# A change to a kernel

A Trainium2 kernel in Tile. Each change is traced through the code before it is run; then its result is given, and at the end why.

## The inputs

From the reference program:

~~~python
D_MODEL = 1024
BATCH = 1
SEQ = 1024
DEPTH = 2
N_META = 16
D_MIX = 1024
FOURIER_HEADS = 4
FOURIER_HEAD_DIM = 64
D_FOURIER = FOURIER_HEADS * FOURIER_HEAD_DIM
POOL_WINDOWS = (2, 4, 8, 16)
N_POOL_GROUPS = 4
POOL_GROUP_DIM = 64
D_POOL = N_POOL_GROUPS * POOL_GROUP_DIM
MLA_HEADS = 4
QK_NOPE_DIM = 128
QK_ROPE_DIM = 64
V_HEAD_DIM = 128
D_ATTN = MLA_HEADS * V_HEAD_DIM
Q_LORA_RANK = 384
KV_LORA_RANK = 256
ROPE_THETA = 10000.0
QUERY_BLOCK = 128
NORM_EPS = 1e-6
IN_SIZES = (D_FOURIER, D_FOURIER, D_POOL, D_POOL, Q_LORA_RANK, KV_LORA_RANK, QK_ROPE_DIM, D_ATTN)
D_IN = 2 * D_FOURIER + 2 * D_POOL + Q_LORA_RANK + KV_LORA_RANK + QK_ROPE_DIM + D_ATTN
DEPTH_2 = 1
PLE_DIM = 256
N_BRANCHES = 4
BRANCH_WIDTH = D_MODEL // 4
HEAD_DIM = 64
N_HEADS = BRANCH_WIDTH // HEAD_DIM
S5_GROUP_CH = 16
S5_GROUPS = BRANCH_WIDTH // S5_GROUP_CH
S5_STATE = 64
RWKV_DECAY_LORA = 64
RWKV_AAA_LORA = 64
RWKV_GATE_LORA = 128
D_FF = 4 * D_MODEL
QBLOCK = 128
LN_EPS = 1e-5
def setup_inputs(seed=0):
    out = dict(first_inputs(seed))
    for name, value in second_inputs(seed + 1).items():
        if name != "x":
            out[name + "_2"] = value
    return out
def setup_inputs(seed=0):
    import zlib
    import numpy as np
    out = dict(_drawn_inputs(seed))
    spreads = {}
    factors = {'q_norm_w': 3.501, 'kv_norm_w': 2.747}
    for name, (base, spread) in spreads.items():
        noise = np.random.default_rng([zlib.crc32(name.encode()), seed]).standard_normal(out[name].shape)
        drawn = base * np.exp(spread * noise) if base else spread * noise
        out[name] = __import__('jax').numpy.asarray(drawn.astype(out[name].dtype))
    for name, factor in factors.items():
        out[name] = (out[name] * factor).astype(out[name].dtype)
    return out
~~~

## The kernel

This version passes the check below. Parts that the changes do not touch are left out, as marked.

~~~python
import math
from contextlib import ExitStack, contextmanager
import numpy as np
import concourse.bacc as bacc
import concourse.bass as bass
import concourse.tile as tile
from concourse import bass_utils, mybir
from concourse.masks import make_identity
from concourse._compat import with_exitstack
F32 = mybir.dt.float32
F32R = mybir.dt.float32r
AF = mybir.ActivationFunctionType
ALU = mybir.AluOpType
AX = mybir.AxisListType
PSUM = bass.MemoryType.PSUM
DRAM = bass.MemoryType.DRAM
P = 128
# ... lines 18 to 23 left out
TCHUNK = [(0, 512), (512, 512)]
KT = 116
# ... lines 26 to 32 stand in the diff
NWEIGHT = 6
NLOAD = 2
class Core:
    def __init__(self, ctx, tc):
        self.tc = tc
        self.nc = tc.nc
        self.pool = ctx.enter_context(tc.tile_pool(name="slots", bufs=NSLOT))
        self.cp = ctx.enter_context(tc.tile_pool(name="consts", bufs=1))
        self.psum = ctx.enter_context(tc.tile_pool(name="banks", bufs=8, space=PSUM))
        self.dr = ctx.enter_context(tc.tile_pool(name="spill", bufs=1, space=DRAM))
        self.n = 0
        self.filler, self.debt = None, 0.0
        nc = self.nc
        self.ident = self.cp.tile([P, P], F32, name="ident")
        make_identity(nc, self.ident)
        self.ones = self.cp.tile([P, P], F32, name="ones")
        nc.vector.memset(self.ones, 1.0)
        self.eps = {}
        for v in (1e-6, 1e-5, 64e-5, 0.0):
            self.eps[v] = self.cp.tile([P, 1], F32, name=self.nm("eps"))
            nc.vector.memset(self.eps[v], v)
    @contextmanager
    def phase(self, name):
        old = self.cp
        with self.tc.tile_pool(name=name, bufs=1) as self.cp:
            yield
        self.cp = old
    def nm(self, s):
        self.n += 1
        return f"{s}_{self.n}"
    def slot(self, s, dt=F32):
        return self.pool.tile([P, W], dt, tag="s", name=self.nm(s), bufs=NSLOT)
    def temp(self, s, dt=F32):
        return self.pool.tile([P, W], dt, tag="t", name=self.nm(s), bufs=NTEMP)
    def side(self, s, dt=F32):
        return self.pool.tile([P, W], dt, tag="l", name=self.nm(s), bufs=NLOAD)
    def bank(self, s):
        return self.psum.tile([P, 512], F32, tag="b", name=self.nm(s), bufs=8)
    def load(self, s, ap):
        t = self.side(s)
        self.nc.sync.dma_start(out=t[:, : ap.shape[-1]], in_=ap)
        return t
    def feed(self, us):
        self.debt += us
        while self.filler is not None and self.debt > 0:
            t = next(self.filler, None)
            if t is None:
                self.filler = None
            else:
# ... lines 82 to 87 stand in the diff
        nc.vector.tensor_tensor(lo, src, hi.bitcast(F32), ALU.subtract)
    def split_new(self, s, src, n, new=None):
        new = new or self.slot
        hi = new(s + "h", F32R)
        lo = new(s + "l", F32R)
        self.split(hi[:, :n], lo[:, :n], src[:, :n])
        return hi, lo
    def weight(self, s, ap):
        part, k, m = ap.shape
        n = k * m
        new = lambda x, dt: self.pool.tile([P, 1040], dt, tag="w", name=self.nm(x), bufs=NWEIGHT)
        raw, hi, lo = new(s, F32), new(s + "h", F32R), new(s + "l", F32R)
        self.nc.sync.dma_start(out=raw[:part, :n].rearrange("p (k m) -> p k m", k=k), in_=ap)
        self.split(hi[:part, :n], lo[:part, :n], raw[:part, :n])
        return (
            hi[:part, :n].rearrange("p (k m) -> p k m", k=k),
            lo[:part, :n].rearrange("p (k m) -> p k m", k=k),
        )
    def mm3(self, out, a, b, start, stop):
        mm = self.nc.tensor.matmul
        mm(out, a[0], b[0], start=start, stop=False)
        mm(out, a[0], b[1], start=False, stop=False)
        mm(out, a[1], b[0], start=False, stop=stop)
    def proj(self, w, x, chunks, evac, off=0):
        wh, wl = w
        for c, (lo, n) in enumerate(chunks):
# ... lines 114 to 131 left out
    def squares(self, tiles, n, off=0):
        nc = self.nc
        acc = None
        for t in tiles:
            sq = self.temp("sq")
# ... lines 137 to 142 left out
    def inv_root(self, dst, acc, n, d, eps, floor=None, heads=None):
        nc = self.nc
        e = 1 if heads is None else 2
        m = P if n % P == 0 else KT
        nt = n // m
        r = self.cp.tile([P, 2 * 9], F32, tag="ir", name=self.nm("ir"), bufs=2)
        ps = self.bank("ms")
        for j in range(nt):
            rhs = self.ones[:, 0:1] if heads is None else heads
            nc.tensor.matmul(ps[:m, j * e : (j + 1) * e], acc[:, j * m : (j + 1) * m], rhs, start=True, stop=True)
        nc.scalar.activation(r[:m, : nt * e], ps[:m, : nt * e], AF.Sqrt, bias=self.eps[eps][:m], scale=1.0 / d)
# ... lines 154 to 167 stand in the diff
    def __init__(self, c, a, l):
        self.c, self.a = c, a
        nc = c.nc
        cs = c.temp("fcs")
        nc.sync.dma_start(out=cs[:, :256], in_=a["fourier_cs"])
        nc.sync.dma_start(out=cs[:, 256:512].rearrange("p (t m) -> p t m", t=2), in_=a["fourier_w"][l])
        self.cw = c.cp.tile([P, 512], F32, name=c.nm("fcw"), tag="fcw")
# ... lines 175 to 203 left out
    def finish(self, gate):
        c, nc, a = self.c, self.c.nc, self.a
        y = [c.temp("fy") for t in range(2)]
        for par in range(2):
# ... lines 208 to 227 left out
            for t in range(2):
# ... lines 229 to 243 left out
                yt = y[t]
# ... lines 245 to 304 left out
        def evac(i, lo, n, ps, g=g, t=t):
# ... lines 306 to 316 left out
class Mla:
    SCALE = (128 + 64) ** -0.5
# ... lines 319 to 345 left out
        scale = self.SCALE
# ... lines 347 to 397 left out
        new = c.slot if h % 2 == 0 else c.side
        kh, kl = new("kh", F32R), new("kl", F32R)
        out[h] = (kh, kl)
        for lo, n in NCHUNK:
# ... lines 402 to 412 left out
        mx = c.cp.tile([P, 8], F32, name=c.nm("mx"), tag="mx", bufs=12)
        parts = []
        for x, (lo, m) in enumerate(NCHUNK):
# ... lines 416 to 435 left out
        gn = sum(n for _, n in grp)
        g0 = grp[0][0]
# ... lines 438 to 440 left out
        ps = c.bank("rb")
        x = 0
        for (_, n), (p, mx) in zip(grp, tiles):
# ... lines 444 to 447 left out
        po = None
        def transposes(b):
            kts = list(range(b * kb, min(9, (b + 1) * kb)))
            if kts[0] % per == 0:
                pts["hl"] = (c.temp("pth", F32R), c.temp("ptl", F32R))
            hi, lo = pts["hl"]
            pt = c.bank("pt")
            x = 0
            for kt in kts:
                for (q0, n), (p, mx) in zip(grp, tiles):
                    nc.tensor.transpose(pt[:KT, x : x + n], p[:n, kt * KT : (kt + 1) * KT], c.ident[:n, :n])
                    x += n
            o = (kts[0] % per) * gn
            c.split(hi[:KT, o : o + x], lo[:KT, o : o + x], pt[:KT, :x])
            for j, kt in enumerate(kts):
                pts[kt] = (hi[:KT, o + j * gn : o + (j + 1) * gn], lo[:KT, o + j * gn : o + (j + 1) * gn])
        def product(b):
            for kt in range(b * kb, min(9, (b + 1) * kb)):
                vh, vl = vt[kt]
                vs = slice((h % 2) * P, (h % 2) * P + P)
                c.mm3(po[:, :gn], (vh[:, vs], vl[:, vs]), pts.pop(kt), kt == 0, kt == 8)
        nb = -(-9 // kb)
# ... lines 470 to 480 left out
    def attend(self, gate, late):
        ks, vts = {}, {0: [], 1: []}
        self.queries()
        for _ in self.keys(0, ks):
            pass
        for _ in self.values(0, vts[0]):
            pass
        lag = 3
        work, waiting = [], []
        slot = 0
        credit = 0.0
        for h in range(4):
            for gi, grp in enumerate(self.groups):
# ... lines 494 to 503 left out
                for q0, n in grp:
                    for _ in self.scores(h, ks[h], q0, n, tiles):
                        slot += 1
                        while waiting and waiting[0][0] <= slot:
                            work.append(waiting.pop(0)[1])
# ... lines 509 to 517 left out
                waiting.append((slot + lag, self.output(h, vts[h // 2], grp, tiles, gate[h])))
# ... lines 519 to 521 left out
        for g in work + [w for _, w in waiting]:
            for _ in g:
                pass
def first_half(c, a, vec, pconst):
# ... lines 526 to 528 left out
    for l in range(2):
# ... lines 530 to 533 left out
        hx = []
# ... lines 535 to 566 left out
        def project(f, silu=False, w=None):
            w = w or c.weight("wi", a["w_in"][l, f])
            t = c.slot("u")
            def evac(i, lo, n, ps):
                nc.vector.tensor_tensor(t[:, lo : lo + n], ps, r[:, lo : lo + n], ALU.mult)
                if silu:
                    nc.scalar.activation(t[:, lo : lo + n], t[:, lo : lo + n], AF.Silu)
            if w in ws:
                return t, evac
            c.proj(w, hx, NCHUNK, evac)
            return t
        at = Mla(c, a, l, last)
# ... lines 579 to 592 left out
        fg = [project(10 + f, True) for f in range(2)]
        py = [pool_prep(c, t, project(2 + t), pconst) for t in range(2)]
# ... lines 595 to 605 left out
        gate = [project(14 + f, True) for f in range(4)]
        del hx
        lo0, n0, chunks = (0, LP, NCHUNK) if not last else (NM, 1024, TCHUNK)
        mx = [None] * 8
# ... lines 610 to 643 left out
    fw = vec[:, 16:24]
# ... lines 645 to 648 left out
def attn_consts(c, a):
    t = c.cp.tile([P, 896], F32R, name="attn_const")
    c.nc.gpsimd.dma_start(out=t, in_=a["attn_const"])
    return {
        "mask_fox": t[:, 0:128],
        "mask_sb": t[:, 128:256],
        "identr": t[:, 256:384],
        "sel": t[:, 384:896],
        "ones": c.ones,
    }
class Heads:
    def __init__(self, c, project, wv, h, fox, consts, f_bias=None):
        self.c, self.fox, self.k = c, fox, consts
# ... lines 662 to 682 left out
        self.project = project
    def pair(self, p):
        c, nc = self.c, self.c.nc
        half = (slice(0, 64), slice(64, 128))
        qs = [c.slot("qa", F32R) for _ in range(2)]
        ks = [c.slot("ka", F32R) for _ in range(2)]
# ... lines 689 to 708 left out
    def forget(self, ff, bias):
# ... lines 710 to 720 left out
        nc.scalar.activation(e, e, AF.Exp, scale=-1.0)
        nc.vector.tensor_scalar(u, e, 1.0, None, ALU.add)
        nc.scalar.activation(l, u, AF.Ln)
        nc.vector.scalar_tensor_tensor(u, u, -1.0, e, ALU.add, ALU.subtract)
        nc.vector.tensor_tensor(l, l, u, ALU.subtract)
        nc.vector.scalar_tensor_tensor(x, x, 0.0, l, ALU.min, ALU.subtract)
        nc.vector.tensor_tensor_scan(e, self.k["ones"][:4, 0:1].to_broadcast([4, n]), x, 0.0, ALU.mult, ALU.add)
        c2 = c.slot("c2", F32R)
        nc.vector.memset(c2[:, :n].bitcast(F32), 0.0)
# ... lines 730 to 742 stand in the diff
            nc.tensor.matmul(o, qa[:, qs], ka[:, ks], start=True, stop=False)
            if lo + m == n:
                mk = self.k["mask_fox" if self.fox else "mask_sb"]
                nc.tensor.matmul(o[:, m - P :], self.k["identr"], mk, start=False, stop=False)
# ... lines 747 to 788 stand in the diff
                pts["hl"] = (c.temp("pth", F32R), c.temp("ptl", F32R))
            hi, lo = pts["hl"]
            pt = c.bank("pt")
            x = 0
# ... lines 793 to 804 stand in the diff
                vs = slice(h * 64, h * 64 + 64)
                ps = po[:64, q0:gn]
# ... lines 807 to 840 stand in the diff
    nc.sync.dma_start(out=t[:, :896], in_=a["rwkv_const"])
    names = ("m_strict", "m_incl", "m_16", "m_32", "bdmask")
    k = {n: t[:, i * P : (i + 1) * P] for i, n in enumerate(names)}
    k.update(bd64=k["bdmask"], eye16=t[:, 640:896])
    return k
class Rwkv:
    DEC = math.exp(-0.5)
    def __init__(self, c, a, project, vec, consts):
        self.c, self.a, self.project, self.vec, self.k = c, a, project, vec, consts
        nc = c.nc
        self.wa2 = c.cp.tile([P, 512], F32, name="wa2")
# ... lines 852 to 859 stand in the diff
        nc.vector.memset(t[:, 0:1], 0.0)
        def evac(i, lo, n, ps):
            nc.scalar.copy(t[:, 1 + lo : 1 + lo + n], ps)
        self.project(f, evac)
        nc.vector.tensor_tensor(d[:, :1024], t[:, 0:1024], t[:, 1:1025], ALU.subtract)
        nc.vector.scalar_tensor_tensor(
            x[:, :1024], d[:, :1024], self.vec["mu"][:, j : j + 1], t[:, 1:1025], ALU.mult, ALU.add
        )
        return x
    def headsum(self, src, evac):
        c, nc = self.c, self.c.nc
        for lo in (0, 512):
            ps = c.bank("hs")
            nc.tensor.matmul(ps, self.k["bd64"], src[:, lo : lo + 512], start=True, stop=True)
            evac(slice(lo, lo + 512), ps)
    def prepare(self, p):
# ... lines 876 to 882 stand in the diff
            ps = c.bank("lw")
            nc.tensor.matmul(ps, self.wa2[0:64, p * P : p * P + P], self.wa[0:64, t], start=True, stop=True)
            nc.scalar.activation(cs[:, t], ps, AF.Sigmoid, bias=col("w0"))
# ... lines 886 to 912 stand in the diff
        self.headsum(pr, lambda t, ps: nc.vector.tensor_tensor(bonus[:, t], ps, v[:, t], ALU.mult))
        bt, kt = c.slot("bt"), c.slot("kt")
        nc.gpsimd.tensor_tensor(al[:, T], al[:, T], kk[:, T], ALU.mult)
        nc.vector.tensor_tensor(bt[:, T], al[:, T], e2[:, T], ALU.mult)
        nc.vector.tensor_tensor(kt[:, T], k[:, T], e2[:, T], ALU.mult)
        ar = [c.slot("ar") for _ in range(2)]
# ... lines 919 to 960 left out
    def half(self, p, i, z, y):
        c, nc, K = self.c, self.c.nc, self.k
        t0 = i * 512
# ... lines 964 to 968 left out
        for rows, uo, ro in ((bt, ut, mr), (kt, ku, kr)):
            for b2 in range(2):
# ... lines 971 to 980 left out
                for e in range(2):
                    v = ps[e].rearrange("p (b j t) -> p b j t", b=2, j=2)
                    for j, (o, mk) in enumerate(((uo, "m_strict"), (ro, "m_incl"))):
                        nc.vector.tensor_tensor(
                            m4(o, P)[:, 2 * b2 : 2 * b2 + 2, e, :],
                            v[:, :, j, :],
# ... lines 987 to 992 stand in the diff
        ch = lambda x: x.rearrange("p (c t) -> p c t", t=64)
        bk = c.temp("bk")
        nc.vector.tensor_tensor(ch(bk[:, 0:512]), ch(bt[:, t0 : t0 + 512]), lam, ALU.mult)
        nc.vector.tensor_tensor(ch(bk[:, 512:1024]), ch(kt[:, t0 : t0 + 512]), lam, ALU.mult)
        rhs = c.temp("rhs")
        def tokens(src, dst):
            ps = c.bank("tt")
# ... lines 1000 to 1011 left out
        ps = c.bank("kv")
# ... lines 1013 to 1017 left out
        for e in range(2):
            nc.scalar.copy(m4(rhs, P)[:, :, e, he[1 - e]], v[:, :, e, :])
        n16, n32, xt, w = c.temp("n16"), c.temp("n32"), c.temp("xt"), c.temp("w")
        q4 = lambda x: x.rearrange("p (m t) -> p m t", m=4)
        def by4(mm, evac):
            for g in range(2):
                ps = c.bank("x")
                for j in range(4):
# ... lines 1026 to 1031 stand in the diff
        mul = lambda x, yy: lambda o, s: nc.tensor.matmul(o, x[:, s], yy[:, s], start=True, stop=True)
# ... lines 1033 to 1038 stand in the diff
        by4(mul(xt, w), lambda t, ps: nc.vector.tensor_tensor(x2[:, t], ps, xd[:, t], ALU.add))
        by4(mul(w, xt), add(xt))
# ... lines 1041 to 1047 left out
        pr, py = c.bank("pr"), c.bank("py")
# ... lines 1049 to 1055 left out
        q = lambda x: x.rearrange("p (b t) -> p b t", b=4)
# ... lines 1057 to 1062 stand in the diff
                for e in range(2):
# ... lines 1064 to 1070 left out
            nc.vector.tensor_tensor(
                q4(gt[:, par * 512 : par * 512 + 512]), q4(ps), K["bdmask"].unsqueeze(1).to_broadcast([P, 4, P]), ALU.mult
# ... lines 1073 to 1078 stand in the diff
                rows = he[par]
                o = ps[he[e], 0:64]
                f = slice(b * P + e * 64, b * P + e * 64 + 64)
                nc.tensor.matmul(
                    o, vb[rows, 512 + f.start : 512 + f.stop], a6[rows, b, e, he[1 - e]], start=True, stop=False
                )
                nc.tensor.matmul(o, kb[rows, f], vb[rows, f], start=False, stop=z is None)
            nz = c.cp.tile([P, 64], F32, name=c.nm("z"), tag="z", bufs=4)
# ... lines 1087 to 1102 left out
        nc.vector.tensor_tensor(y[:, t0 + s : t0 + 512], py[:, s:512], ry[:, 512 + s : 1024], ALU.add)
        return z
    def norm(self, p, y):
        c, nc, vec = self.c, self.c.nc, self.vec
        T = slice(0, 1024)
        col = lambda n: vec[n][:, p : p + 1]
# ... lines 1109 to 1118 stand in the diff
            t = slice(lo, lo + 512)
            ps = c.bank("g2")
# ... lines 1121 to 1129 stand in the diff
                k = 2 * p + i
                self.dgather = c.dr.tile([8, 8, 16, 16], F32, name=f"dg{k}")
                self.dscatter = c.dr.tile([8, 8, 16, 16], F32, name=f"ds{k}")
                z = self.half(p, i, z, y)
            self.norm(p, y)
            out(p, y)
class S5:
    T = 128
# ... lines 1138 to 1146 left out
    def parameters(self):
# ... lines 1148 to 1155 left out
        dt, mag, ang, k, si, co = (next(w) for _ in range(6))
# ... lines 1157 to 1162 left out
        for part in TURN:
# ... lines 1164 to 1166 left out
        nc.scalar.activation(co, ang, AF.Sin, scale=0.5)
        TT(co, co, co, ALU.mult)
        v.tensor_scalar(co, co, -2.0, 1.0, ALU.mult, ALU.add)
        nr, li, den, t1, fre, fim = (next(w) for _ in range(6))
# ... lines 1171 to 1189 left out
        cc = c.slot("s5c")
        nc.scalar.copy(cc[:, 0:256], bc[:, 512:768])
        nc.scalar.activation(cc[:, 256:512], bc[:, 768:1024], AF.Copy, scale=-1.0)
        self.cc = cc
# ... lines 1194 to 1202 left out
        self.bz = [c.slot("s5z") for _ in range(2)]
        ps = c.bank("s5t")
        for x in range(4):
            nc.tensor.transpose(ps[:, x * P : (x + 1) * P], bb[:, x * P : (x + 1) * P], c.ident)
        for r in range(2):
            g.memset(self.bz[r][:, :1024], 0.0)
            for s in range(2):
                for j in range(4):
                    rows = slice(32 * j, 32 * j + 32)
# ... lines 1212 to 1214 left out
        T = self.T
# ... lines 1216 to 1218 left out
        C, S, M, X = tv(cosT), tv(sinT), tv(magT), tv(tm)
# ... lines 1220 to 1222 left out
        while n < T:
            b = lambda x: x[:, :, n - 1 : n].to_broadcast([P, 8, n])
            lo, hi, th = slice(0, n), slice(n, 2 * n), slice(0, n)
            TT(C[:, :, hi], C[:, :, lo], b(C), ALU.mult)
            TT(X[:, :, th], S[:, :, lo], b(S), ALU.mult)
            TT(C[:, :, hi], C[:, :, hi], X[:, :, th], ALU.subtract)
            TT(S[:, :, hi], S[:, :, lo], b(C), ALU.mult)
            TT(X[:, :, th], C[:, :, lo], b(S), ALU.mult)
            TT(S[:, :, hi], S[:, :, hi], X[:, :, th], ALU.add)
            n *= 2
# ... lines 1233 to 1300 stand in the diff
            nc.scalar.activation(y[s][:, :1024], y[s][:, :1024], AF.Gelu_apprx_tanh)
        yx = [c.split_new("yg", y[s], 1024, c.temp) for s in range(2)]
        for s in range(2):
            w = c.weight("glu", self.a["s5_glu"][s])
            sg = c.temp("sg")
            def evac(i, lo, n, ps):
                t = slice(lo, lo + n)
# ... lines 1308 to 1313 stand in the diff
    hx = [c.split_new("x", x2[k], 1024) for k in range(8)]
    del x2[:]
# ... lines 1316 to 1352 stand in the diff
        for p in range(2):
# ... lines 1354 to 1360 stand in the diff
            t = merged[f] if first else c.slot("mt")
# ... lines 1362 to 1364 left out
            c.proj(c.weight("wb", a["w_branch"][n, f]), yx, TCHUNK, evac)
            if not first:
                nc.gpsimd.tensor_tensor(merged[f][:, T], merged[f][:, T], t[:, T], ALU.add)
    mx = []
# ... lines 1369 to 1385 left out
    hx = []
# ... lines 1387 to 1435 left out
def layer_norm(c, ts, g, b):
    nc = c.nc
    for lo in (0, 512):
        t = slice(lo, lo + 512)
        ps = c.bank("lm")
# ... lines 1441 to 1443 left out
        for f in range(8):
            nc.vector.scalar_tensor_tensor(ts[f][:, t], ps, -1.0 / 1024, ts[f][:, t], ALU.mult, ALU.add)
            sq = c.temp("lsq")
# ... lines 1447 to 1475 left out
def first_constants():
# ... lines 1477 to 1486 left out
    hi, lo = _round12(tab)
# ... lines 1488 to 1491 left out
    cs = np.zeros((P, 256))
# ... lines 1493 to 1538 left out
    st = lambda f: np.stack([f(l) for l in range(2)])
# ... lines 1540 to 1556 left out
    fox = np.where(i[None, :] <= i[:, None], 0.0, -1e30)
# ... lines 1558 to 1563 left out
    same = lambda n: s // n == t // n
    rwkv = [
        same(64) & (s < t),
        same(64) & (s <= t),
        same(32) & (s // 16 > t // 16),
        same(64) & (s // 32 > t // 32),
        same(64),
# ... lines 1571 to 1619 left out
    bias = np.zeros((P, 1), w["fox_f_bias"].dtype)
# ... lines 1621 to 1623 left out
        "w_in_2": _wtiles(w["w_in"], [ar(s, s + P) for s in starts]),
        "w_fv": _vtiles(w["w_in"][:, 768:1028]),
        "w_sv": _vtiles(w["w_in"][:, 2564:2820]),
# ... lines 1627 to 1639 left out
    t = c.cp.tile([P, sum(VEC2_COLS) + 1], F32, name="vec2")
    c.nc.sync.dma_start(out=t, in_=ap)
    vec, x = {}, 0
    for (n, _), w in zip(VEC2, VEC2_COLS):
# ... lines 1644 to 1657 left out
    vec2 = load_vec2(c, a["vec2"])
# ... lines 1659 to 1665 left out
def kernel(**inputs):
# ... lines 1667 to 1671 left out
    for name in IN_NAMES:
        v = np.ascontiguousarray(host[name])
        arrays[f"in_{name}_dram"] = v
        args.append(nc.dram_tensor(f"in_{name}_dram", v.shape, mybir.dt.from_np(v.dtype), kind="ExternalInput").ap())
    args.append(nc.dram_tensor("out_0_dram", (8, P, 1024), F32, kind="ExternalOutput").ap())
# ... lines 1677 to 1681 left out
~~~

## The check

Each version is built for the chip and then run in the instruction-level simulator with its race detector on. The run must end, and the outputs must be finite and agree with the reference within bounds. A version can fail by a data race, a semaphore race, a deadlock, NaN or inf, wrong values, a read of memory that it has not written, or a refusal by the build. The simulator fills memory that was never written with NaN and refuses most reads of bytes that still belong to an earlier tile. Tile gives a tile its slot at its first write; tiles of one tag take their slots in the order in which the code first writes them, while other ready work may be reordered; a deadlock over slots is found when the kernel is built.

## Change 1, to the kernel above

~~~diff
--- before.py
+++ after.py
@@ -26,7 +26,6 @@
 TURN = (6.28125, 0.001934051513671875, 1.2556659146094242e-06)
 PI_BELOW = 3.1415925
 ALPHA = 2.0**0.25
-SPILLED = (0, 2)
 MLP_CHUNKS = (6, 6, 5, 5, 5, 5)
 NSLOT = 29
 NTEMP = 11
@@ -82,6 +81,8 @@
                 self.debt -= t
         if self.filler is None:
             self.debt = 0.0
+    def drain(self):
+        self.feed(1e9)
     def split(self, hi, lo, src):
         nc = self.nc
         nc.scalar.copy(hi, src)
@@ -154,14 +155,17 @@
         if floor is not None:
             nc.vector.tensor_scalar(r[:m, : nt * e], r[:m, : nt * e], floor, None, ALU.max)
         nc.vector.reciprocal(r[:m, : nt * e], r[:m, : nt * e])
+        if heads is not None:
+            nc.vector.tensor_copy(
+                dst[:, :n].rearrange("p (j e) -> p j e", e=64), r[:, : 2 * nt].unsqueeze(2).to_broadcast([P, 2 * nt, 64])
+            )
         per = 512 // m
         for j0 in range(0, nt, per):
             ps = self.bank("mb")
             k = min(per, nt - j0)
             for j in range(j0, j0 + k):
                 o = ps[:, (j - j0) * m : (j - j0 + 1) * m]
-                col = r[:m, j * e : (j + 1) * e]
-                lhs = col.to_broadcast([m, P]) if e == 1 else col.unsqueeze(2).to_broadcast([m, 2, 64])
+                lhs = r[:m, j : j + 1].to_broadcast([m, P]) if heads is None else dst[:, j * P : (j + 1) * P]
                 nc.tensor.matmul(o, lhs, self.ident[:m, :m], start=True, stop=True)
             nc.scalar.copy(dst[:, j0 * m : j0 * m + k * m], ps[:, : k * m])
 class Fourier:
@@ -730,13 +734,15 @@
         nc.scalar.copy(c2[0:4, :n], e)
         nc.vector.tensor_tensor(c2[32:36, :n], e, c2[0:4, :n].bitcast(F32), ALU.subtract)
         self.c2 = c2
-    def scores(self, qk, h, i):
+    def scores(self, qk, h, i, tiles):
         c, nc = self.c, self.c.nc
         (qa, me), (ka, kl) = qk
         qs = slice(i * P, (i + 1) * P)
         n = (i + 1) * P
         parts = []
-        for lo in range(0, n, 512):
+        if self.fox:
+            mx = c.cp.tile([P, 6], F32, name=c.nm("mx"), tag="mx", bufs=14)
+        for x, lo in enumerate(range(0, n, 512)):
             m = min(512, n - lo)
             ks = slice(lo, lo + m)
             o = c.bank("sc")[:, :m]
@@ -747,42 +753,43 @@
             if self.fox:
                 nc.tensor.matmul(o, self.k["sel"][:, h * P : (h + 1) * P], self.c2[:, ks], start=False, stop=False)
             nc.tensor.matmul(o, qa[me, qs], kl[me, ks], start=False, stop=True)
-            parts.append((lo, m, o))
-        return parts, n
-    def weights(self, qk, h, i):
+            parts.append((ks, o))
+            if self.fox:
+                nc.vector.tensor_reduce(mx[:, x : x + 1], o, AX.X, ALU.max, negate=True)
+            if lo + m == n:
+                p = c.temp("p")
+                if self.fox:
+                    self.exponentials(p, parts, mx)
+                    tiles.append((i, p, mx))
+                else:
+                    self.sticks(p, parts, n)
+                    tiles.append((i, p, None))
+            yield m * (3 if self.fox else 2) * 0.42e-3
+    def exponentials(self, p, parts, mx):
+        nc = self.c.nc
+        if len(parts) == 2:
+            nc.vector.tensor_tensor(mx[:, 0:1], mx[:, 0:1], mx[:, 1:2], ALU.min)
+        for x, (ks, o) in enumerate(parts):
+            nc.scalar.activation(p[:, ks], o, AF.Exp, bias=mx[:, 0:1], accum_out=mx[:, 2 + x : 3 + x])
+        if len(parts) == 2:
+            nc.vector.tensor_tensor(mx[:, 2:3], mx[:, 2:3], mx[:, 3:4], ALU.add)
+        nc.vector.reciprocal(mx[:, 4:5], mx[:, 2:3])
+    def sticks(self, p, parts, n):
         c, nc = self.c, self.c.nc
-        parts, n = self.scores(qk, h, i)
-        p = c.temp("p")
-        if self.fox:
-            mx = c.cp.tile([P, 6], F32, name=c.nm("mx"), tag="mx", bufs=8)
-            for x, (lo, m, ps) in enumerate(parts):
-                nc.vector.tensor_reduce(mx[:, x : x + 1], ps, AX.X, ALU.max, negate=True)
-            if len(parts) == 2:
-                nc.vector.tensor_tensor(mx[:, 0:1], mx[:, 0:1], mx[:, 1:2], ALU.min)
-            for x, (lo, m, ps) in enumerate(parts):
-                nc.scalar.activation(
-                    p[:, lo : lo + m], ps, AF.Exp, bias=mx[:, 0:1], accum_out=mx[:, 2 + x : 3 + x]
-                )
-            if len(parts) == 2:
-                nc.vector.tensor_tensor(mx[:, 2:3], mx[:, 2:3], mx[:, 3:4], ALU.add)
-            nc.vector.reciprocal(mx[:, 4:5], mx[:, 2:3])
-            nc.vector.tensor_scalar(p[:, :n], p[:, :n], mx[:, 4:5], None, ALU.mult)
-        else:
-            r = c.temp("rest")
-            for lo, m, ps in parts:
-                nc.scalar.activation(r[:, 1 + lo : 1 + lo + m], ps, AF.Sigmoid, scale=-1.0)
-                nc.scalar.activation(p[:, lo : lo + m], ps, AF.Sigmoid)
-            nc.vector.memset(r[:, n + 1 : n + 2], 1.0)
-            nc.vector.tensor_tensor_scan(
-                r[:, n:0:-1], r[:, n:0:-1], self.k["ones"][:, 0:1].to_broadcast([P, n]), 1.0, ALU.mult, ALU.mult
-            )
-            nc.gpsimd.tensor_tensor(p[:, :n], p[:, :n], r[:, 2 : n + 2], ALU.mult)
-        return p
-    def output(self, h, tiles, ptiles, y):
+        r = c.temp("rest")
+        for ks, o in parts:
+            nc.scalar.activation(r[:, 1 + ks.start : 1 + ks.stop], o, AF.Sigmoid, scale=-1.0)
+            nc.scalar.activation(p[:, ks], o, AF.Sigmoid)
+        nc.vector.memset(r[:, n + 1 : n + 2], 1.0)
+        nc.vector.tensor_tensor_scan(
+            r[:, n:0:-1], r[:, n:0:-1], self.k["ones"][:, 0:1].to_broadcast([P, n]), 1.0, ALU.mult, ALU.mult
+        )
+        nc.gpsimd.tensor_tensor(p[:, :n], p[:, :n], r[:, 2 : n + 2], ALU.mult)
+    def output(self, h, group, y):
         c, nc = self.c, self.c.nc
+        tiles = [i for i, _, _ in group]
         g0, gn = tiles[0], len(tiles) * P
         nk = tiles[-1] + 1
-        po = c.bank("po")
         pts = {}
         def transposes(b):
             if b % 2 == 0:
@@ -793,12 +800,13 @@
             o = (b % 2) * 512
             for kt in range(2 * b, min(nk, 2 * b + 2)):
                 x0 = x
-                for i, p in zip(tiles, ptiles):
+                for i, p, _ in group:
                     if kt <= i:
                         nc.tensor.transpose(pt[:, x : x + P], p[:, kt * P : (kt + 1) * P], c.ident)
                         x += P
                 pts[kt] = (hi[:, o + x0 : o + x], lo[:, o + x0 : o + x], gn - (x - x0))
             c.split(hi[:, o : o + x], lo[:, o : o + x], pt[:, :x])
+            return x / P * 0.107
         def product(b):
             for kt in range(2 * b, min(nk, 2 * b + 2)):
                 (ph, pl, q0), (vh, vl) = pts.pop(kt), self.v[kt]
@@ -807,34 +815,63 @@
                 nc.tensor.matmul(ps, vh[:, vs], ph, start=(kt == 0), stop=False)
                 nc.tensor.matmul(ps, vl[:, vs], ph, start=False, stop=False)
                 nc.tensor.matmul(ps, vh[:, vs], pl, start=False, stop=(kt == nk - 1))
+            return 6 * gn * 0.42e-3
         nb = -(-nk // 2)
         d = 2
+        yt = y[h // 2][(h % 2) * 64 : (h % 2) * 64 + 64, g0 * P : g0 * P + gn]
+        po = None
         for b in range(nb + d):
+            t = 0.0
             if b < nb:
-                transposes(b)
+                t += transposes(b)
+            if b == min(1, nb - 1) and self.fox:
+                rb = c.bank("rb")
+                for x, (_, _, mx) in enumerate(group):
+                    nc.tensor.matmul(
+                        rb[:64, x * P : x * P + P], mx[:, 4:5].to_broadcast([P, 64]), c.ident, start=True, stop=True
+                    )
+                nc.scalar.copy(yt, rb[:64, :gn])
+                t += 0.107 * len(group)
             if b >= d:
-                product(b - d)
-            yield
-        nc.scalar.copy(y[h // 2][(h % 2) * 64 : (h % 2) * 64 + 64, g0 * P : g0 * P + gn], po[:64, :gn])
-        yield
-    def attend(self, y):
-        pending, left = None, 0
+                if po is None:
+                    po = c.bank("po")
+                t += product(b - d)
+            if b == nb + d - 1:
+                if self.fox:
+                    nc.vector.tensor_tensor(yt, po[:64, :gn], yt, ALU.mult)
+                else:
+                    nc.scalar.copy(yt, po[:64, :gn])
+            yield t
+    def attend(self, y, idle):
+        c = self.c
+        work, clock, credit = [], 0.0, 0.0
+        def spend(t):
+            nonlocal clock, credit
+            clock += t
+            c.feed(t * idle)
+            credit = min(credit + t * 1.1, 3.0)
+            while work and work[0][0] <= clock and credit > 0:
+                u = next(work[0][1], None)
+                if u is None:
+                    work.pop(0)
+                else:
+                    clock += u
+                    credit -= u
         for h in range(4):
             if h % 2 == 0:
                 qk = self.pair(h // 2)
-            for tiles in ((6, 7), (4, 5), (2, 3), (0, 1)):
-                ptiles = []
-                for j, i in enumerate(tiles):
-                    ptiles.append(self.weights(qk[h % 2], h, i))
-                    if pending is not None:
-                        share = -(-left // (len(tiles) - j))
-                        for _ in range(share):
-                            next(pending, None)
-                        left -= share
-                pending = self.output(h, tiles, ptiles, y)
-                left = tiles[-1] // 2 + 1 + 3
-        for _ in pending:
-            pass
+            for g in ((6, 7), (4, 5), (2, 3), (0, 1)):
+                tiles = []
+                while len(work) > 1:
+                    for t in work.pop(0)[1]:
+                        c.feed(t * idle)
+                for i in g:
+                    for t in self.scores(qk[h % 2], h, i, tiles):
+                        spend(t)
+                work.append((clock + 2.0, self.output(h, tiles, y)))
+        for _, g in work:
+            for t in g:
+                c.feed(t * idle)
 def rwkv_consts(c, a):
     nc = c.nc
     t = c.slot("rwkv_const")
@@ -852,8 +889,6 @@
         nc.sync.dma_start(out=self.wa2, in_=a["rwkv_lora"])
         self.wa = self.shifted(12, 6, c.slot)
         nc.scalar.activation(self.wa[0:64, :1024], self.wa[0:64, :1024], AF.Tanh)
-        self.g1 = self.shifted(13, 7, c.slot)
-        nc.scalar.activation(self.g1[:, :1024], self.g1[:, :1024], AF.Sigmoid)
     def shifted(self, f, j, new):
         c, nc = self.c, self.c.nc
         t, d, x = c.temp("rp"), c.temp("rd"), new("rx")
@@ -876,7 +911,7 @@
         c, nc, vec = self.c, self.c.nc, self.vec
         col = lambda n: vec[n][:, p : p + 1]
         T = slice(0, 1024)
-        r, k, v = self.shifted(6 + p, p, c.temp), self.shifted(8 + p, 2 + p, c.temp), self.shifted(10 + p, 4 + p, c.slot)
+        k = self.shifted(8 + p, 2 + p, c.temp)
         cs, al = c.temp("cs"), c.temp("al")
         for lo in (0, 512):
             t = slice(lo, lo + 512)
@@ -886,27 +921,23 @@
             ps = c.bank("la")
             nc.tensor.matmul(ps, self.wa2[64:128, p * P : p * P + P], self.wa[64:128, t], start=True, stop=True)
             nc.scalar.activation(al[:, t], ps, AF.Sigmoid, bias=col("a0"))
-        mask = c.temp("mask")
-        nc.gpsimd.memset(mask[:, T], 1.0)
-        nc.gpsimd.memset(mask[:, 0:1024:64], 0.0)
-        nc.vector.tensor_tensor_scan(cs[:, T], mask[:, T], cs[:, T], 0.0, ALU.mult, ALU.add)
+        sq, rn = c.temp("sq"), c.temp("rn")
+        nc.scalar.activation(sq[:, T], k[:, T], AF.Square, scale=col("k_k"))
+        r = self.shifted(6 + p, p, c.temp)
+        c.inv_root(rn, sq, 1024, 1, 0.0, 1e-12, self.heads)
+        nc.vector.tensor_tensor_scan(cs[:, T], self.mask[:, T], cs[:, T], 0.0, ALU.mult, ALU.add)
         e1, e2 = c.temp("e1"), c.temp("e2")
         nc.vector.memset(e1[:, 0:1], 1.0)
         nc.scalar.activation(e1[:, 1:1025], cs[:, T], AF.Exp, scale=-self.DEC)
         nc.scalar.activation(e2[:, T], cs[:, T], AF.Exp, scale=self.DEC)
         self.lam = c.cp.tile([P, 16], F32, name=c.nm("lam"), tag="lam", bufs=2)
         nc.vector.tensor_copy(self.lam, e1[:, 64:1025:64])
-        sq = cs
-        nc.scalar.activation(sq[:, T], k[:, T], AF.Square, scale=col("k_k"))
-        rn = c.temp("rn")
-        self.headsum(sq, lambda t, ps: nc.scalar.activation(rn[:, t], ps, AF.Sqrt))
-        nc.vector.tensor_scalar(rn[:, T], rn[:, T], 1e-12, None, ALU.max)
-        nc.vector.reciprocal(rn[:, T], rn[:, T])
-        kk = c.temp("kk")
+        kk = sq
         nc.vector.scalar_tensor_tensor(kk[:, T], k[:, T], col("k_k"), rn[:, T], ALU.mult, ALU.mult)
         u = rn
-        nc.gpsimd.tensor_scalar(u[:, T], al[:, T], -1.0, col("k_a"), ALU.add, ALU.mult)
+        nc.vector.tensor_scalar(u[:, T], al[:, T], -1.0, col("k_a"), ALU.add, ALU.mult)
         nc.vector.scalar_tensor_tensor(k[:, T], u[:, T], 1.0, k[:, T], ALU.add, ALU.mult)
+        v = self.shifted(10 + p, 4 + p, c.slot)
         pr = u
         nc.vector.scalar_tensor_tensor(pr[:, T], r[:, T], col("r_k"), k[:, T], ALU.mult, ALU.mult)
         bonus = c.slot("bonus")
@@ -987,6 +1018,7 @@
                             K[mk].unsqueeze(1).to_broadcast([P, 2, P]),
                             ALU.mult,
                         )
+        c.feed(2)
         xd = self.block_inverse(ut)
         vb, kb = c.slot("vb"), c.temp("kb")
         lam = self.lam[:, 8 * i : 8 * i + 8].unsqueeze(2).to_broadcast([P, 8, 64])
@@ -1026,6 +1058,7 @@
                     m = 4 * g + j
                     mm(ps[:, j * P : (j + 1) * P], slice(m * P, (m + 1) * P))
                 evac(slice(g * 512, g * 512 + 512), ps)
+            c.feed(1)
         def lower(t, ps):
             for o, mk in ((n16, "m_16"), (n32, "m_32")):
                 nc.vector.tensor_tensor(q4(o[:, t]), q4(ps), K[mk].unsqueeze(1).to_broadcast([P, 4, P]), ALU.mult)
@@ -1033,6 +1066,7 @@
         add = lambda x: lambda t, ps: nc.vector.tensor_tensor(x[:, t], ps, x[:, t], ALU.add)
         cpy = lambda x: lambda t, ps: nc.scalar.copy(x[:, t], ps)
         by4(lambda o, s: nc.tensor.transpose(o, ut[:, s], c.ident), lower)
+        c.feed(22)
         by4(lambda o, s: nc.tensor.transpose(o, xd[:, s], c.ident), cpy(xt))
         by4(mul(n16, xd), cpy(w))
         x2 = c.temp("x2")
@@ -1057,6 +1091,7 @@
         nc.vector.tensor_tensor(q(ry[:, 0:512]), q(pr), a4[:, :, 1, :], ALU.add)
         nc.scalar.copy(ry[:, 512:1024], py)
         gt = c.slot("gt")
+        c.feed(1)
         for par in range(2):
             ps = c.bank("g")
             for b in range(4):
@@ -1073,6 +1108,7 @@
             )
         py = c.bank("py")
         for j in range(8):
+            c.feed(0.7)
             b, par = j // 2, j % 2
             ps = c.bank("z")
             for e in range(2):
@@ -1109,10 +1145,9 @@
         m, sq = c.temp("gm"), c.temp("gs")
         self.headsum(y, lambda t, ps: nc.vector.scalar_tensor_tensor(y[:, t], ps, -1.0 / 64, y[:, t], ALU.mult, ALU.add))
         nc.scalar.activation(sq[:, T], y[:, T], AF.Square)
-        self.headsum(
-            sq, lambda t, ps: nc.scalar.activation(m[:, t], ps, AF.Sqrt, bias=c.eps[64e-5], scale=1.0 / 64)
-        )
-        nc.vector.reciprocal(m[:, T], m[:, T])
+        c.feed(2)
+        c.inv_root(m, sq, 1024, 64, 64e-5, heads=self.heads)
+        c.feed(1)
         nc.vector.scalar_tensor_tensor(y[:, T], y[:, T], col("lnx_g"), m[:, T], ALU.mult, ALU.mult)
         nc.vector.scalar_tensor_tensor(y[:, T], y[:, T], col("lnx_b"), self.bonus[:, T], ALU.add, ALU.add)
         for lo in (0, 512):
@@ -1121,9 +1156,19 @@
             nc.tensor.matmul(ps, self.wa2[:, 256 + p * P : 256 + (p + 1) * P], self.g1[:, t], start=True, stop=True)
             nc.vector.tensor_tensor(y[:, t], ps, y[:, t], ALU.mult)
     def run(self, out):
-        c = self.c
+        c, nc = self.c, self.c.nc
+        self.heads = c.cp.tile([P, 2], F32, name="heads")
+        nc.vector.memset(self.heads, 0.0)
+        for e in range(2):
+            nc.vector.memset(self.heads[e * 64 : e * 64 + 64, e : e + 1], 1.0)
+        self.mask = c.temp("mask")
+        nc.vector.memset(self.mask[:, :1024], 1.0)
+        nc.vector.memset(self.mask[:, 0:1024:64], 0.0)
         for p in range(2):
             self.prepare(p)
+            if p == 0:
+                self.g1 = self.shifted(13, 7, c.slot)
+                nc.scalar.activation(self.g1[:, :1024], self.g1[:, :1024], AF.Sigmoid)
             y = c.slot("yr")
             z = None
             for i in range(2):
@@ -1233,68 +1278,85 @@
         v.tensor_copy(M, mag.unsqueeze(2).to_broadcast([P, 8, T]))
         v.memset(M[:, :, 0], 0.0)
         self.C, self.S, self.M, self.mag = cosT, sinT, magT, mag
-    def run(self, y, dcol):
+    def chain(self, s, y, dcol):
         c, nc = self.c, self.c.nc
         v, g = nc.vector, nc.gpsimd
         T = self.T
-        carry = [None, None]
-        for k in range(1024 // T):
-            for s in range(2):
-                tok = slice(k * T, (k + 1) * T)
-                half = slice(s * 512, s * 512 + 512)
-                C, S = self.C[:, half], self.S[:, half]
-                bu = [c.bank("bu") for _ in range(2)]
-                for r in range(2):
-                    for j in range(4):
-                        nc.tensor.matmul(
-                            bu[r][:, j * T : (j + 1) * T],
-                            self.bz[r][:, (4 * s + j) * P : (4 * s + j + 1) * P],
-                            self.u[s][:, tok],
-                            start=True,
-                            stop=True,
-                        )
-                w, t = c.temp("sw"), c.temp("st")
-                re, im, t0, t1 = w[:, :512], w[:, 512:1024], t[:, :512], t[:, 512:1024]
-                v.tensor_tensor(re, bu[0], C, ALU.mult)
-                v.tensor_tensor(t0, bu[1], S, ALU.mult)
-                g.tensor_tensor(re, re, t0, ALU.add)
-                v.tensor_tensor(im, bu[1], C, ALU.mult)
-                v.tensor_tensor(t1, bu[0], S, ALU.mult)
-                g.tensor_tensor(im, im, t1, ALU.subtract)
-                if carry[s] is not None:
-                    for x, cr in ((re, carry[s][:, 0:4]), (im, carry[s][:, 4:8])):
-                        v.tensor_tensor(x[:, 0:512:T], x[:, 0:512:T], cr, ALU.add)
-                for x in (re, im):
-                    v.tensor_tensor_scan(x, self.M[:, half], x, 0.0, ALU.mult, ALU.add)
-                xs, t = c.temp("sx"), c.temp("st")
-                xr, xi, t0, t1 = xs[:, :512], xs[:, 512:1024], t[:, :512], t[:, 512:1024]
-                v.tensor_tensor(xr, re, C, ALU.mult)
-                g.tensor_tensor(t0, im, S, ALU.mult)
-                v.tensor_tensor(xr, xr, t0, ALU.subtract)
-                g.tensor_tensor(xi, im, C, ALU.mult)
-                v.tensor_tensor(t1, re, S, ALU.mult)
-                v.tensor_tensor(xi, xi, t1, ALU.add)
-                if k + 1 < 1024 // T:
-                    nc_ = c.cp.tile([P, 8], F32, name=c.nm("scar"), tag="scar", bufs=4)
-                    m = self.mag[:, 4 * s : 4 * s + 4]
-                    v.tensor_tensor(nc_[:, 0:4], xr[:, T - 1 : 512 : T], m, ALU.mult)
-                    v.tensor_tensor(nc_[:, 4:8], xi[:, T - 1 : 512 : T], m, ALU.mult)
-                    carry[s] = nc_
-                ps = c.bank("sy")
+        half = slice(s * 512, s * 512 + 512)
+        C, S = self.C[:, half], self.S[:, half]
+        carry = None
+        def inputs(k):
+            bu = [c.bank("bu") for _ in range(2)]
+            for r in range(2):
                 for j in range(4):
-                    rows = slice(32 * j, 32 * j + 32)
-                    col = slice((4 * s + j) * 32, (4 * s + j) * 32 + 32)
-                    f = slice(j * T, (j + 1) * T)
-                    nc.tensor.matmul(ps[rows, :T], self.cc[:, col], xr[:, f], start=True, stop=False, tile_position=(0, 32 * j))
                     nc.tensor.matmul(
-                        ps[rows, :T],
-                        self.cc[:, 256 + col.start : 256 + col.stop],
-                        xi[:, f],
-                        start=False,
+                        bu[r][:, j * T : (j + 1) * T],
+                        self.bz[r][:, (4 * s + j) * P : (4 * s + j + 1) * P],
+                        self.u[s][:, k * T : (k + 1) * T],
+                        start=True,
                         stop=True,
-                        tile_position=(0, 32 * j),
                     )
-                v.scalar_tensor_tensor(y[s][:, tok], self.u[s][:, tok], dcol[:, s : s + 1], ps[:, :T], ALU.mult, ALU.add)
+            return bu
+        n = 1024 // T
+        bu = inputs(0)
+        yield
+        for k in range(n):
+            tok = slice(k * T, (k + 1) * T)
+            w, t = c.temp("sw"), c.temp("st")
+            re, im, t0, t1 = w[:, :512], w[:, 512:1024], t[:, :512], t[:, 512:1024]
+            v.tensor_tensor(re, bu[0], C, ALU.mult)
+            v.tensor_tensor(t0, bu[1], S, ALU.mult)
+            g.tensor_tensor(re, re, t0, ALU.add)
+            v.tensor_tensor(im, bu[1], C, ALU.mult)
+            v.tensor_tensor(t1, bu[0], S, ALU.mult)
+            g.tensor_tensor(im, im, t1, ALU.subtract)
+            yield
+            if k + 1 < n:
+                bu = inputs(k + 1)
+            for i, x in enumerate((re, im)):
+                if carry is not None:
+                    v.tensor_tensor(x[:, 0:512:T], x[:, 0:512:T], carry[:, 4 * i : 4 * i + 4], ALU.add)
+                v.tensor_tensor_scan(x, self.M[:, half], x, 0.0, ALU.mult, ALU.add)
+            yield
+            xs, t = c.temp("sx"), c.temp("st")
+            xr, xi, t0, t1 = xs[:, :512], xs[:, 512:1024], t[:, :512], t[:, 512:1024]
+            g.tensor_tensor(t0, im, S, ALU.mult)
+            v.tensor_tensor(xr, re, C, ALU.mult)
+            g.tensor_tensor(xi, im, C, ALU.mult)
+            v.tensor_tensor(t1, re, S, ALU.mult)
+            yield
+            v.tensor_tensor(xr, xr, t0, ALU.subtract)
+            v.tensor_tensor(xi, xi, t1, ALU.add)
+            if k + 1 < n:
+                carry = c.cp.tile([P, 8], F32, name=c.nm("scar"), tag="scar", bufs=4)
+                m = self.mag[:, 4 * s : 4 * s + 4]
+                v.tensor_tensor(carry[:, 0:4], xr[:, T - 1 : 512 : T], m, ALU.mult)
+                v.tensor_tensor(carry[:, 4:8], xi[:, T - 1 : 512 : T], m, ALU.mult)
+            ps = c.bank("sy")
+            for j in range(4):
+                rows = slice(32 * j, 32 * j + 32)
+                col = slice((4 * s + j) * 32, (4 * s + j) * 32 + 32)
+                f = slice(j * T, (j + 1) * T)
+                nc.tensor.matmul(ps[rows, :T], self.cc[:, col], xr[:, f], start=True, stop=False, tile_position=(0, 32 * j))
+                nc.tensor.matmul(
+                    ps[rows, :T],
+                    self.cc[:, 256 + col.start : 256 + col.stop],
+                    xi[:, f],
+                    start=False,
+                    stop=True,
+                    tile_position=(0, 32 * j),
+                )
+            v.scalar_tensor_tensor(y[s][:, tok], self.u[s][:, tok], dcol[:, s : s + 1], ps[:, :T], ALU.mult, ALU.add)
+            yield
+    def run(self, y, dcol):
+        chains = [self.chain(s, y, dcol) for s in range(2)]
+        for _ in range(3):
+            next(chains[0])
+        while chains:
+            for g in list(chains):
+                if next(g, 0) == 0:
+                    chains.remove(g)
+                self.c.feed(1.1)
     def gate(self, y, bcol):
         c, nc = self.c, self.c.nc
         for s in range(2):
@@ -1308,6 +1370,33 @@
                 nc.scalar.activation(sg[:, t], ps, AF.Sigmoid, bias=bcol[:, s : s + 1])
             c.proj(w, yx, TCHUNK, evac)
             nc.vector.tensor_tensor(y[s][:, :1024], y[s][:, :1024], sg[:, :1024], ALU.mult)
+def gate_filler(c, a, hx, gd, pool):
+    nc = c.nc
+    def weight(u):
+        raw = pool.tile([P, 512], F32, tag="fr", name=c.nm("fr"), bufs=2)
+        t = c.side("fw", F32R)
+        nc.sync.dma_start(
+            out=raw.rearrange("p (k m) -> p k m", k=4), in_=a["w_in_2"][18 + u // 2][:, 4 * (u % 2) : 4 * (u % 2) + 4, :]
+        )
+        c.split(t[:, 0:512], t[:, 512:1024], raw)
+        return t
+    w = weight(0)
+    for f in range(32):
+        ps = [c.bank("fg") for _ in TCHUNK]
+        for part in range(2):
+            now = w
+            if (f, part) != (31, 1):
+                w = weight(2 * f + part + 1)
+            for o, (lo, n) in zip(ps, TCHUNK):
+                for j in range(4):
+                    k = 4 * part + j
+                    wh, wl = now[:, j * P : (j + 1) * P], now[:, 512 + j * P : 512 + (j + 1) * P]
+                    c.mm3(o, (wh, wl), [x[:, lo : lo + n] for x in hx[k]], k == 0, k == 7)
+                    yield 0.65
+        for o, (lo, n) in zip(ps, TCHUNK):
+            s = pool.tile([P, 512], F32, tag="fg", name=c.nm("fg"), bufs=1)
+            nc.scalar.activation(s, o, AF.Sigmoid)
+            nc.sync.dma_start(out=gd[f // 8, f % 8][:, lo : lo + n], in_=s)
 def second_half(c, a, x2, vec2, out):
     nc = c.nc
     T = slice(0, 1024)
@@ -1316,37 +1405,32 @@
     def project(f, evac):
         c.proj(c.weight("w2", a["w_in_2"][f]), hx, TCHUNK, evac)
     yd = c.dr.tile([4, 2, P, 1024], F32, name="branches")
-    gd = c.dr.tile([2, 8, P, 1024], F32, name="gates")
+    gd = c.dr.tile([4, 8, P, 1024], F32, name="gates")
     def keep(n):
         def put(p, y):
             nc.sync.dma_start(out=yd[n, p], in_=y[:, T])
         return put
-    def gate(n, f, new):
-        s = new("gate")
-        project(18 + 8 * n + f, lambda i, lo, m, ps: nc.scalar.activation(s[:, lo : lo + m], ps, AF.Sigmoid))
-        return s
-    with c.phase("rwkv"):
-        Rwkv(c, a, project, vec2, rwkv_consts(c, a)).run(keep(2))
-    with c.phase("s5"):
-        y = [c.slot("ys") for _ in range(2)]
-        s5 = S5(c, a, project, None)
-        s5.run(y, vec2["s5_d"])
-        s5.gate(y, vec2["s5_b"])
-        for p in range(2):
-            keep(0)(p, y[p])
-        del s5, y
-    for i, n in enumerate(SPILLED):
-        for f in range(8):
-            s = gate(n, f, c.temp)
-            nc.sync.dma_start(out=gd[i, f], in_=s[:, T])
-    with c.phase("heads"):
-        k = attn_consts(c, a)
-        for n, fox in ((1, True), (3, False)):
-            y = [c.slot("yh") for _ in range(2)]
-            Heads(c, project, a["w_fv" if fox else "w_sv"], hx, fox, k, vec2["fox"]).attend(y)
+    with c.phase("branches"):
+        c.filler = gate_filler(c, a, hx, gd, c.cp)
+        with c.phase("rwkv"):
+            Rwkv(c, a, project, vec2, rwkv_consts(c, a)).run(keep(2))
+        with c.phase("s5"):
+            y = [c.slot("ys") for _ in range(2)]
+            s5 = S5(c, a, project, None)
+            s5.run(y, vec2["s5_d"])
+            s5.gate(y, vec2["s5_b"])
             for p in range(2):
-                keep(n)(p, y[p])
-            del y
+                keep(0)(p, y[p])
+            del s5, y
+        with c.phase("heads"):
+            k = attn_consts(c, a)
+            for n, fox in ((1, True), (3, False)):
+                y = [c.slot("yh") for _ in range(2)]
+                Heads(c, project, a["w_fv" if fox else "w_sv"], hx, fox, k, vec2["fox"]).attend(y, 0.7)
+                for p in range(2):
+                    keep(n)(p, y[p])
+                del y
+        c.drain()
     merged = [None] * 8
     for n in (0, 2, 1, 3):
         yx = []
@@ -1354,7 +1438,7 @@
             t = c.load("yb", yd[n, p])
             yx.append(c.split_new("yb", t, 1024))
         for f in range(8):
-            s = c.load("gs", gd[SPILLED.index(n), f]) if n in SPILLED else gate(n, f, c.slot)
+            s = c.load("gs", gd[n, f])
             first = merged[f] is None
             if first:
                 merged[f] = c.temp("mg")
~~~

### Trace

1. Hunks in order.
- `SPILLED` goes; `Core.drain` calls `feed(1e9)`.
- `inv_root`: with `heads`, `dst` is filled from `r` and used as the stationary operand.
- `Heads.scores` becomes a generator with `mx` (tag "mx", 14 bufs). `exponentials` and `sticks` are split out. `output` normalises after the product through bank "rb". `attend` gets a work list.
- `Rwkv`: `g1` moves into `run`, `prepare` is reordered, and `mask` becomes one temp living across both `p`. `feed` calls are added, and `norm` uses `inv_root`.
- `S5.run`: two interleaved `chain` generators.
- `gate_filler`: tags "fr" (2), "fg" (1), side tag "l" (2), two banks, DRAM `gd` of 4 x 8.
- The merge loop loads every gate from `gd`.

2. `inv_root`, n=1024: m=128, nt=8, e=2. `r[:, 2j+h]` holds token tile j, head h. The copy views `dst[:, :1024]` as [128,16,64] and `r[:, :16]` as [128,16,64], so `dst[:, j*128+h*64+c] = r[:, 2j+h]`. Is the transpose right? `lhs.T @ ident` puts `lhs[token, channel]` at [channel, token], as wanted. For j0=0 the products read columns 0..511 before the copy overwrites them; j0=4 reads 512..1023, untouched by the first copy. Tile orders that WAR pair. `eps[0.0]` and `eps[64e-5]` are created in `Core`. Each [128,2] product has its own `start=True` with one matmul, so cleared bits lose nothing.

3. Could a caller reach this with n not a multiple of 64? Both printed callers pass 1024. `r` has 18 columns, room for nine tiles, but no printed first-half call passes heads. The left-out lines could hold one; the printed lines show none.

4. `self.heads` is zeroed and its two halves set before `prepare(0)`; `self.mask` likewise. `wa2` and `wa` come from `__init__`. `g1` is written after `prepare(0)` and first read in `norm(0)`. `v` is written before the `headsum` lambda reads it.

5. Temps in `prepare`, limit 11. At `r = self.shifted`: mask, k, cs, al, sq, plus rp, rd, rx, giving 8. After `rn`, `e1`, `e2`: mask, k, cs, al, sq, r, rn, e1, e2 give 9. At `v = self.shifted(..., c.slot)` cs is dead: 8 plus rp, rd gives 10. It fits. `kk = sq` overwrites squares that `inv_root` has already consumed.

6. Temps in `half`: mask adds one. The printed live set around `x2` is mask, kb, rhs, xd (allocation unprinted), n16, n32, xt, w, x2, so about 9; `bk` ends after its token transposes. `ut`, `mr`, `ku`, `kr` are allocated in left-out lines. The printed lines stay within 11.

7. Filler. Does `u` stay in range? u runs 0..63, giving `w_in_2` index 18..49, halves 0:4 and 4:8. At (f, part)=(0,0) `now` is unit 0 and unit 1 is loaded; at (0,1) `now` is unit 1 and unit 2 takes unit 0's slot after its eight `mm3` calls; at (31,1) nothing is loaded. Two "l" slots suffice. k==0 starts and k==7 stops each bank, with no other group in it. `gd[f // 8, f % 8]` matches the old n, f numbering. The last chunk is stored before exhaustion, and `c.drain()` runs before the merge. Both filler sides are then dead, so `c.load` can rotate.

8. Could another "l" user sit inside the filler's life and wedge? Printed `load`/`side` calls are in `Mla` and the merge, both outside. Left-out initialisers cannot be settled.

9. PSUM, 8 banks. S5: each chain carries 2 "bu", one "sy", filler 2: 2+2+1+2=7. `inputs(k+1)` comes after all reads of `bu` k were traced. Attention: 2 "sc", one "po", one "pt" or "rb", filler 2: 6. The RWKV j loop has py, z and filler 2. None exceeds 8.

10. S5 sequence, k=0: no carry. Stage 2 scans, stage 3 writes t0, xr, xi, t1, stage 4 subtracts and adds, then the carry is formed before k=1 stage 2. k=7: no `inputs`, no carry, y columns 896..1023 written. `yield` gives None, and `next(g, 0) == 0` is true only at exhaustion. The three initial `next` calls offset chain 0 only. Temps per chain peak at w, xs, t; across both, 3+2=5. "scar" has 4 buffers for two live carries.

11. Attention temps. While group C is scored, `work` holds one earlier group B: 2 p, up to two pth/ptl pairs (4), C's 2 p, "rest" 1, so 9. At `pair(1)` groups (2,3) and (0,1) wait. Scores of (0,1) cost 0.16+0.32 us, under the 2.0 delay, so neither has started: 4 p. `while len(work) > 1` drains before the next score. "mx" has at most four live against 14.

12. Late normalisation. "rb" gets `mx[:,4:5]` broadcast as [128,64] times identity, so row c, column q is 1/sum of query q; x follows group order, as the columns of `po` do. For group (0,1), nb=1: b=0 writes rb and yt, b=2 does the product and multiplies. For (6,7), nb=4: rb at b=1, the product starts at b=2, the multiply comes at b=5. yt is written before it is read. Is the multiply legal at h=1? `po` starts at partition 0 in PSUM and `yt` at 64 in SBUF. The Trainium skill's VectorE page has the compiler compare starts of SBUF inputs only, and one PSUM input is allowed. It closes.

13. Generators: `tiles` is a fresh list per group, complete before `output` is first advanced. h and the slices are parameters. `self.v` and `y` stay fixed within an `attend`.

14. Space. "branches" adds 2*2048+2048=6144 bytes; mx grows by six 32-byte tiles, 192. W is unprinted, and key tiles reach column 9*116=1044. At 1044, a tile's 4176 bytes pad to 4192, and 42 give 176064; weights 6*4160=24960; ident, ones and eps 1152: 202176. With branches 208320, plus heads 3584+448=4032 gives 212352, against about 212,800. That leaves about 450 for vec2 and left-out constants. RWKV's printed tiles (2048+128+1024+32+192=3424) are smaller. It is tight but not shown over; the full total cannot be formed.

15. Weighing: no ordering, index or slot count fails in the printed lines. The riskiest new access is the filler's two-slot side rotation across yields, closed by `now` being fully read before the second next `weight` call. Remaining doubt lies in SBUF space and unprinted `side` or heads callers. The forecast is a pass.

Verdict before the run: it passes the check (chance of passing: 73 in 100).

### Result

The version passed the check.

## Why change 1 passed

A near version deadlocked:

~~~text
DeadlockException: Deadlock detected!
Tile w2l_2797_17902 (needed by I-17905, InstTensorTensor from kernel.py::89) is waiting for a slot of tag 'w' of pool 'slots' (bufs=6); all of that tag's slots are held by sbvh_2773_17664, sbvh_2776_17670, sbvl_2774_17665, sbvl_2777_17671, w2_2795_17900, w2h_2796_17901.
Tile mx_2625_16889 (needed by I-16894, InstTensorReduce from kernel.py::758) is waiting for a slot of tag 'mx' of pool 'heads' (bufs=8); all of that tag's slots are held by mx_2556_16513, mx_2563_16550, mx_2570_16588, mx_2579_16621, mx_2586_16643, mx_2589_16653, mx_2608_16811, mx_2617_16852.
[cut]
~~~

From that version to this one:

~~~diff
--- before.py
+++ after.py
@@ -742,5 +742,5 @@
         parts = []
         if self.fox:
-            mx = c.cp.tile([P, 6], F32, name=c.nm("mx"), tag="mx", bufs=8)
+            mx = c.cp.tile([P, 6], F32, name=c.nm("mx"), tag="mx", bufs=14)
         for x, lo in enumerate(range(0, n, 512)):
             m = min(512, n - lo)
@@ -863,4 +863,7 @@
             for g in ((6, 7), (4, 5), (2, 3), (0, 1)):
                 tiles = []
+                while len(work) > 1:
+                    for t in work.pop(0)[1]:
+                        c.feed(t * idle)
                 for i in g:
                     for t in self.scores(qk[h % 2], h, i, tiles):
~~~

`attend` is where it could most easily have broken. Output work is paid from a capped credit, `credit = min(credit + t * 1.1, 3.0)`. For fox group (6,7), scores cost about 2.42 us and earn about 2.66. Its output costs about 4.40: 15 transposes, `rb` and four products. The backlog therefore grows.

`while len(work) > 1:` finishes all but one older group before new scores are traced. The live `mx` tiles are then two waiting plus two being scored, four in all, and pending `p` tiles stay within `NTEMP = 11`.

The near version lacked that loop and had `bufs=8`. Its message shows eight `mx` tiles held and a ninth needed by the `tensor_reduce`. The name gap from 2589 to 2608 suggests `pair(1)`, so the eight tiles are likely those of four groups whose output had not yet reached its `rb` matmuls. Each `mx` is last read by the `rb` matmul in `output`, traced after the ninth request. That output's `pth`/`ptl` also come behind the new `p` in tag "t". The exact cycle is not named; the tag `w` line is likely a consequence.

The rule, from the check's description and the message: slots of one tag are given in the code's first-write order, so once all of that tag's slots are held, their releases must not all depend on work placed behind the next request. By count the loop alone suffices; 14 buffers without it is not run.

On a chip. No chip run of this version is shown, and a pass in the simulator leaves that open.

The trace in hindsight. Step 11 decided it: it quotes the loop, carries two waiting groups into `pair(1)` and counts four live `mx`. The recount agrees: 0.16+0.32 us is under the 2.0 delay, and 2+4+2+1 gives 9 temps. Step 15 named the filler's side rotation as riskiest, while the near version broke at the attention queue; step 11 had already closed that. Steps 3, 6, 8 and 14 rested on left-out lines, as did the temps inside `pair` in step 11. The pass settles that slots and SBUF space suffice for this build and that no unprinted caller breaks the check.

To carry over. When a change defers consumers in a work queue fed by a cost credit, bound the queue's length from the code, then count the tiles of each tag that all unfinished entries hold when the next one is requested.
